# A change to a kernel

A Trainium2 kernel in raw Bass for eight cores. Each change is traced through the code before it is run; then its result is given, and at the end why.

## The inputs

From the reference program:

~~~python
D_MODEL = 4096
BATCH = 4
SEQ = 4096
DEPTH = 1
CHUNK = 64
N_META = 16
Q_BLOCK = 128
NEG_INF = -1e30
RMS_EPS = 1e-6
MIX_WIDTH = D_MODEL
DIFF_WIDTH = MIX_WIDTH // 2
MLA_WIDTH = MIX_WIDTH - DIFF_WIDTH
DIFF_HEAD_DIM = 128
DIFF_V_DIM = 2 * DIFF_HEAD_DIM
DIFF_HEADS = DIFF_WIDTH // DIFF_V_DIM
DIFF_QK_WIDTH = DIFF_HEADS * 2 * DIFF_HEAD_DIM
MLA_NOPE = 128
MLA_ROPE = 64
MLA_V_DIM = 128
MLA_HEADS = MLA_WIDTH // MLA_V_DIM
Q_LORA = 1536
KV_LORA = 512
ROPE_THETA = 10000.0
IN_SIZES = (DIFF_QK_WIDTH, DIFF_QK_WIDTH, DIFF_WIDTH, DIFF_WIDTH,
            Q_LORA, KV_LORA, MLA_ROPE, MLA_WIDTH)
IN_WIDTH = sum(IN_SIZES)
kernel_name = 'hybrid_diffattn_mla_meta_chunk_causal'
def setup_inputs(seed: int = 0) -> dict:
    key = jax.random.key(seed)
    ks = jax.random.split(key, 16)
    f32 = jnp.float32
    nrm = lambda k, shape, s: jax.random.normal(k, shape, f32) * s
    gain = lambda k, shape: 1.0 + 0.02 * jax.random.normal(k, shape, f32)
    return {
        'x': nrm(ks[0], (BATCH, SEQ, D_MODEL), 1.0),
        'meta_tokens': nrm(ks[1], (N_META, D_MODEL), 1.0),
        'norm_pre': gain(ks[2], (DEPTH, D_MODEL)),
        'w_in': nrm(ks[3], (DEPTH, D_MODEL, IN_WIDTH), D_MODEL ** -0.5),
        'diff_lambda_q1': nrm(ks[4], (DEPTH, DIFF_HEAD_DIM), 0.1),
        'diff_lambda_k1': nrm(ks[5], (DEPTH, DIFF_HEAD_DIM), 0.1),
        'diff_lambda_q2': nrm(ks[6], (DEPTH, DIFF_HEAD_DIM), 0.1),
        'diff_lambda_k2': nrm(ks[7], (DEPTH, DIFF_HEAD_DIM), 0.1),
        'diff_subln': gain(ks[8], (DEPTH, DIFF_V_DIM)),
        'mla_norm_q': gain(ks[9], (DEPTH, Q_LORA)),
        'mla_norm_kv': gain(ks[10], (DEPTH, KV_LORA)),
        'w_uq': nrm(ks[11], (DEPTH, Q_LORA, MLA_HEADS * (MLA_NOPE + MLA_ROPE)), Q_LORA ** -0.5),
        'w_ukv': nrm(ks[12], (DEPTH, KV_LORA, MLA_HEADS * (MLA_NOPE + MLA_V_DIM)), KV_LORA ** -0.5),
        'w_out': nrm(ks[13], (DEPTH, MIX_WIDTH, D_MODEL), MIX_WIDTH ** -0.5),
        'norm_post': gain(ks[14], (DEPTH, D_MODEL)),
    }
~~~

## The kernel

This version passes the check below. Parts that the changes do not touch are left out, as marked.

~~~python
from contextlib import ExitStack
import numpy as np
import concourse.bass as bass
import concourse.mybir as mybir
from concourse.bass_utils import run_bass_kernel_spmd
F32 = mybir.dt.float32
BF16 = mybir.dt.bfloat16
AF = mybir.ActivationFunctionType
ALU = mybir.AluOpType
AX = mybir.AxisListType
ENGS = ['pe', 'act', 'dve', 'pool', 'sp']
SEM_CAP = 12000
DEBUG = False
class T:
    __slots__ = ('name', 'w', 'r')
    def __init__(self, name=''):
        self.name = name
        self.w = None
        self.r = []
class Op:
    __slots__ = ('eng', 'fn', 'raw', 'oth', 'dma', 'key', 'sig', 'sem', 'val', 'name')
class Prog:
# ... lines 23 to 27 left out
    def add(self, eng, fn, reads=(), writes=(), dma=0, key=None, name='', ports=()):
        op = Op()
        op.eng, op.fn, op.dma, op.key, op.sig, op.name = eng, fn, dma, key, False, name
        op.sem = None
        op.val = 0
        raw, oth = set(), set()
        for t in reads:
            if t.w is not None:
                raw.add(t.w)
        for t in writes:
            if t.w is not None:
                oth.add(t.w)
            for r in t.r:
                oth.add(r)
        for t in reads:
            if not dma:
                t.r = [r for r in t.r if r.dma or r.eng != eng]
            t.r.append(op)
        for t in writes:
            t.w = op
            t.r = []
        for t in ports:
            if t.w is not None and t.w.eng != eng:
                oth.add(t.w)
            t.w = op
        raw.discard(op)
        oth.discard(op)
        op.raw, op.oth = raw, oth
        self.ops[eng].append(op)
        if dma:
            assert key is not None
            self.all_dma.append(op)
        else:
            self.last[eng] = op
        return op
    def barrier(self):
        deps = set(self.all_dma)
        for e in ENGS:
            if self.last[e] is not None:
# ... lines 67 to 75 left out
    def _needed(self, op):
        out = []
        for d in op.raw:
            if d.fn is None:
# ... lines 80 to 83 left out
        for d in op.oth:
            if d.fn is None:
# ... lines 86 to 90 left out
    def emit(self, stack):
        nc = self.nc
        need = {}
        for e in ENGS:
            for op in self.ops[e]:
                nd = self._needed(op)
                need[id(op)] = nd
# ... lines 98 to 100 left out
        def newsem(tag):
            nsem[0] += 1
            return stack.enter_context(nc.semaphore(f"s{nsem[0]}_{tag}"))
        keystate = {}
        for e in ENGS:
            cur = None
            cnt = 0
            for op in self.ops[e]:
                if op.fn is None:
                    continue
                if op.dma:
                    st = keystate.get(op.key)
                    if st is None or st[1] + 16 * op.dma > SEM_CAP:
# ... lines 114 to 118 left out
                elif op.sig:
                    if cur is None or cnt + 1 > SEM_CAP:
# ... lines 121 to 125 left out
        handles = {'pe': 'tensor', 'act': 'scalar', 'dve': 'vector', 'pool': 'gpsimd', 'sp': 'sync'}
        with nc.Block() as block:
            for e in ENGS:
                ops = self.ops[e]
                def body(eng, ops=ops):
                    waited = {}
                    for op in ops:
                        w = {}
                        for d in need[id(op)]:
# ... lines 135 to 141 left out
                        if op.fn is None:
# ... lines 143 to 150 left out
                        elif op.sig:
                            assert ins is not None, op.name
                            ins.then_inc(op.sem, 1)
                getattr(block, handles[e])(body)
class Arena:
# ... lines 156 to 161 left out
    def alloc(self, free_shape, dtype, name=''):
# ... lines 163 to 173 left out
        elif len(free_shape) == 3:
# ... lines 175 to 179 left out
    def at(self, lo, free_shape, dtype):
# ... lines 181 to 184 left out
        t = T()
        for a, b, o in self.recs:
            if a < lo + nbytes and lo < b:
                t.r += [r for r in list(o.r) + [o.w] if r is not None and r not in t.r]
        self.recs.append((lo, lo + nbytes, t))
        self.place[id(t)] = (lo, (nbytes + 63) // 64 * 64)
        return ap, t
    def flat(self, t, dtype):
        lo, n = self.place[id(t)]
# ... lines 194 to 202 left out
def heir(*olds):
    t = T()
    for o in olds:
        t.r += list(o.r) + ([o.w] if o.w is not None else [])
# ... lines 207 to 217 left out
NTOK = 4112
NOWN = 2048
INW = 12352
C_DQ, C_DK, C_DV, C_DG, C_CQ, C_CKV, C_KR, C_MG = 0, 2048, 4096, 6144, 8192, 9728, 10240, 10304
EPS = 1e-6
# ... lines 223 to 228 left out
def build_nc():
# ... lines 230 to 235 left out
    xT = din("xT", [8, 128, 32, 512])
# ... lines 237 to 243 left out
    gpre_d = din("gpre", [128, 32])
    gcq_d = din("gcq", [128, 12])
    gckv_d = din("gckv", [128, 4])
    gsub_d = din("gsub", [1, 256])
    gpost_d = din("gpost", [1, D])
    lam4_d = din("lam4", [4, 128])
    ident_d = din("ident", [128, 128])
    cosk_d = din("cosk", [128, NTOK])
    sink_d = din("sink", [128, NTOK])
# ... lines 253 to 267 left out
    MIX = dscr("MIX", [16, 128, 4096], BF16)
    CK = dscr("CK", [4, 128, NTOK], BF16)
    CQ = dscr("CQ", [12, 128, NOWN], BF16)
    UT = dscr("UT", [4, 128, 32, 512], BF16)
    RP = dscr("RP", [4, 512], F32)
    WOB = nc.dram_tensor("WOB", [16, 128, 8192], BF16, kind="Internal").ap()
    stack = ExitStack()
    with stack:
        arena_t = stack.enter_context(nc.sbuf_tensor("arena", [128, ARENA_BYTES // 4], F32))
        ps_t = stack.enter_context(nc.psum_tensor("ps", [128, 4096], F32))
        P = Prog(nc)
        bank = [ps_t[:, i * 512:(i + 1) * 512] for i in range(8)]
        Tb = [T(f"bank{i}") for i in range(8)]
        dram_T = {}
        def DT(*key):
            t = dram_T.get(key)
            if t is None:
                t = T(str(key))
                dram_T[key] = t
            return t
        A = Arena(arena_t[:], ARENA_BYTES)
        identf = A.alloc([128], F32)
        identb = A.alloc([128], BF16)
        onesb = A.alloc([128], BF16)
        onesf = A.alloc([128], F32)
        gpre = A.alloc([32], F32)
        gcq = A.alloc([12], F32)
        gckv = A.alloc([4], F32)
        gsubB = A.alloc([256], F32)
        lams = A.alloc([8], F32)
        epsc = A.alloc([1], F32)
# ... lines 299 to 315 stand in the diff
            identb=identb, onesb=onesb, Tc=Tc, neglam=neglam, Tlam=Tlam,
            abias_d=abias_d, b2d_d=b2d_d,
            QD=QD, KD=KD, VD=VD, GD=GD, QN=QN, QR=QR, KN=KN, KR=KR, VM=VM, GM=GM, MIX=MIX, w_out=w_out, WOB=WOB))
        cC['main'](const_base, left, keep)
        P.barrier()
        P.emit(stack)
        print("semaphores used:", P.nsem, "ops:", {e: len(P.ops[e]) for e in ENGS})
    return nc
def stage_a(nc, P, A, bank, Tb, DT, c):
# ... lines 325 to 331 stand in the diff
    umo = A.off
    uTm = A.alloc([32, 16], BF16)
    TuTm = T()
    so = A.off
    slab_raw = [A.alloc([8192], BF16, 'slab') for _ in range(3)]
    Tslab = [T() for _ in range(3)]
    ro = A.off
    Rpre = A.alloc([2064], F32)
    TRp = [T() for _ in range(5)]
    rtok = A.alloc([33], F32)
    Trt = [[T() for _ in range(5)] for _ in range(2)]
    xfp = [(A.alloc([512], F32), T()) for _ in range(6)]
    fp = Rot(xfp[0:3])
    acc = A.alloc([512], F32)
    Tacc = T()
    stb = Rot([(A.alloc([512], BF16), T()) for _ in range(4)])
    print("stage A arena bytes", A.off)
    mmb = Rot([0, 1, 2, 3, 4, 5, 6])
    SSB = 7
    sqb = [None]
    def lam_of():
        lamt, Tlt = fp.next()
        lamw, Tlw = fp.next()
        lams, Tlam = c['lams'], c['Tlam']
# ... lines 356 to 361 stand in the diff
            P.add('dve', lambda e, i=i: e.reduce_sum(out=lams[:, i:i + 1], in_=lw4[:, i, :], axis=AX.X), reads=[Tlw], writes=[Tlam])
            P.add('act', lambda e, i=i: e.activation(out=lams[:, 2 + i:3 + i], in_=lams[:, i:i + 1], func=AF.Exp), reads=[Tlam], writes=[Tlam])
        P.add('dve', lambda e: e.tensor_sub(out=lams[:, 4:5], in0=lams[:, 3:4], in1=lams[:, 2:3]), reads=[Tlam], writes=[Tlam])
        P.add('dve', lambda e: e.tensor_scalar_add(out=lams[:, 5:6], in0=lams[:, 4:5], scalar1=-0.2), reads=[Tlam], writes=[Tlam])
    def store(dst, src, srcT, dstTs):
        P.add('sp', lambda e: e.dma_start(out=dst, in_=src), reads=[srcT], writes=dstTs, dma=1, key=('st', id(srcT)))
    def rsqrt(dst, src, inv, rT, wT):
        P.add('act', lambda e: e.activation(out=dst, in_=src, func=AF.Ln, bias=epsc[:, 0:1], scale=inv), reads=rT + [Tc], writes=[wT])
        P.add('act', lambda e: e.activation(out=dst, in_=dst, func=AF.Exp, scale=-0.5), reads=[wT], writes=[wT])
    def rtok_of(phase, t, nblk, n, row, Trow):
        b = mmb.next()
        for i in range(nblk):
            nt = min(128, n)
            P.add('pe', lambda e, i=i, nt=nt: e.matmul(bank[b][0:nt, i:i + 1], lhsT=row[:, 128 * i:128 * i + nt], rhs=identf[:, 0:1], start=True, stop=True),
                  reads=[Trow, Tc], writes=[Tb[b]])
        c0 = 16 * phase + 4 * t if t < 4 else 32
        nt = min(128, n)
        P.add('dve', lambda e: e.tensor_copy(out=rtok[0:nt, c0:c0 + nblk], in_=bank[b][0:nt, 0:nblk]), reads=[Tb[b]], writes=[Trt[phase][t]])
    def prep(phase, t, bufs, lead, q):
        mt = 2 * t + phase
        xr = Rot(bufs)
        held = []
# ... lines 384 to 408 stand in the diff
        P.add('pe', lambda e: e.matmul(bank[SSB], lhsT=onesf, rhs=row, start=True, stop=True), reads=[Trow, Tc], writes=[Tb[SSB]])
        rsqrt(row, bank[SSB], 1.0 / D, [Tb[SSB]], Trow)
        for _ in range(3):
            yield
        rtok_of(phase, t, 4, 512, row, Trow)
        if phase == 1:
            P.add('sp', lambda e: e.dma_start(out=RP[t:t + 1, :], in_=row[0:1, :]), reads=[Trow], writes=[DT('RP', t)], dma=1, key='rp')
        yield
    def idle(n):
        for _ in range(n):
            yield
    def load_meta():
# ... lines 421 to 427 stand in the diff
            yield
        P.add('pe', lambda e: e.matmul(bank[SSB][:, 0:16], lhsT=onesf, rhs=Rpre[:, 2048:2064], start=True, stop=True), reads=[TRp[4], Tc], writes=[Tb[SSB]])
        rsqrt(Rpre[:, 2048:2064], bank[SSB][:, 0:16], 1.0 / D, [Tb[SSB]], TRp[4])
        for _ in range(6):
            yield
        rtok_of(0, 4, 1, 16, Rpre[:, 2048:2064], TRp[4])
        yield
    bg = [None]
    early = [None]
    after = [None]
    def tick():
        if bg[0] is not None:
            if next(bg[0], 'end') == 'end':
                bg[0] = None
    phase_ = [0]
    ticks_at = {15}
    def tile_of(t):
        ph = phase_[0]
        if t == 4:
            return dict(n=16, u=lambda k: uTm[:, k, :], Tu=lambda k: TuTm, R=Rpre[:, 2048:2064], TR=TRp[4], g0=0, rc=32, blks=[(0, 16)], Trt=Trt[0][4])
        return dict(n=512, u=lambda k: uT[:, t, k, :], Tu=lambda k: TuT[t][k], R=Rpre[:, 512 * t:512 * t + 512], TR=TRp[t], g0=16 + 1024 * t + 512 * ph, own0=512 * t,
                    rc=16 * ph + 4 * t, blks=[(128 * i, 128) for i in range(4)], Trt=Trt[ph][t])
    def mm_fm(ti, wv, Tw, col):
        b = mmb.next()
        n = ti['n']
        for k in range(32):
            P.add('pe', lambda e, k=k: e.matmul(bank[b][:, 0:n], lhsT=wv[:, k, col:col + 128], rhs=ti['u'](k), start=(k == 0), stop=(k == 31)),
                  reads=[Tw, ti['Tu'](k)], writes=[Tb[b]])
            if k in ticks_at:
                tick()
        return b
    def evac_scaled(b, ti, dst, dTs):
        n = ti['n']
        sb, Tsb = stb.next()
        P.add('dve', lambda e: e.tensor_tensor(out=sb[:, 0:n], in0=bank[b][:, 0:n], in1=ti['R'], op=ALU.mult), reads=[Tb[b], ti['TR']], writes=[Tsb])
        store(dst, sb[:, 0:n], Tsb, dTs)
    def job_fm(dst_fn):
        def run(t, buf, Tw):
            ti = tile_of(t)
            wv = buf.rearrange("p (k n) -> p k n", k=32)
            for blk in range(2):
                b = mm_fm(ti, wv, Tw, 128 * blk)
                if early[0] is not None and blk == 0:
                    next(early[0], None)
                dst, dTs = dst_fn(blk, ti)
                evac_scaled(b, ti, dst, dTs)
                tick()
        return run
    krt = []
    def kr_tables(ti):
# ... lines 478 to 485 stand in the diff
        n, g0 = ti['n'], ti['g0']
        wv = buf[:, 0:4096].rearrange("p (k n) -> p k n", k=32)
        b = mm_fm(ti, wv, Tw, 0)
        if not krt:
            kr_tables(ti)
        ck, Tck, sk, Tsk = krt.pop(0)
        if t < (4 if phase_[0] == 0 else 3):
            kr_tables(tile_of(t + 1))
        P.add('dve', lambda e: e.tensor_tensor(out=ck[:, 0:n], in0=ck[:, 0:n], in1=ti['R'], op=ALU.mult), reads=[Tck, ti['TR']], writes=[Tck])
        P.add('dve', lambda e: e.tensor_tensor(out=sk[:, 0:n], in0=sk[:, 0:n], in1=ti['R'], op=ALU.mult), reads=[Tsk, ti['TR']], writes=[Tsk])
        rotate(b, n, ck, Tck, sk, Tsk, KR[:, g0:g0 + n], [DT('KR', g0)])
        tick()
    def rotate(b, n, ck, Tck, sk, Tsk, dst, dTs, t1=None, Tt1=None):
        t2, Tt2 = fp.next()
        for q in range(4):
            s0, d0 = 32 * q, 32 * (q ^ 1)
            P.add('dve', lambda e, s0=s0, d0=d0: e.tensor_tensor(out=t2[d0:d0 + 32, 0:n], in0=bank[b][s0:s0 + 32, 0:n], in1=sk[s0:s0 + 32, 0:n], op=ALU.mult), reads=[Tb[b], Tsk], writes=[Tt2])
        if t1 is None:
            t1, Tt1 = ck, Tck
        P.add('dve', lambda e: e.tensor_tensor(out=t1[:, 0:n], in0=bank[b][:, 0:n], in1=ck[:, 0:n], op=ALU.mult), reads=[Tb[b], Tck], writes=[Tt1])
        sb, Tsb = stb.next()
        P.add('dve', lambda e: e.tensor_tensor(out=sb[:, 0:n], in0=t1[:, 0:n], in1=t2[:, 0:n], op=ALU.add), reads=[Tt1, Tt2], writes=[Tsb])
        store(dst, sb[:, 0:n], Tsb, dTs)
    def job_tm(kind, sl):
        def run(t, buf, Tw):
            ti = tile_of(t)
            wv = buf.rearrange("p (k n) -> p k n", k=32)
            for bi, (c0, nt) in enumerate(ti['blks']):
                b = mmb.next()
                for k in range(32):
                    P.add('pe', lambda e, k=k, c0=c0, nt=nt, b=b: e.matmul(bank[b][0:nt, 0:256], lhsT=ti['u'](k)[:, c0:c0 + nt], rhs=wv[:, k, :], start=(k == 0), stop=(k == 31)),
                          reads=[Tw, ti['Tu'](k)], writes=[Tb[b]])
                rc = ti['rc'] + bi
                if kind == 'v':
                    sb, Tsb = stb.next()
                    P.add('act', lambda e, nt=nt, rc=rc, sb=sb, b=b: e.activation(out=sb[0:nt, 0:256], in_=bank[b][0:nt, 0:256], func=AF.Copy, scale=rtok[0:nt, rc:rc + 1]),
                          reads=[Tb[b], ti['Trt']], writes=[Tsb])
                    g0 = ti['g0'] + c0
                    store(VD[g0:g0 + nt, sl * 256:(sl + 1) * 256], sb[0:nt, 0:256], Tsb, [DT('VD', g0, sl)])
                else:
                    sf, Tsf = fp.next()
# ... lines 527 to 533 stand in the diff
                if bi % 2 == 1 or nt < 128:
                    tick()
        return run
    def slabs_of(kv_only):
        out = []
        for sl in range(2):
            out.append(('w', C_CKV + 256 * sl, job_fm(lambda blk, ti, sl=sl: (CK[2 * sl + blk][:, ti['g0']:ti['g0'] + ti['n']], [DT('CK', ti['g0'], 2 * sl + blk)]))))
        for sl in range(8):
            out.append(('w', C_DK + 256 * sl, job_fm(lambda blk, ti, sl=sl: (KD[2 * sl + blk][:, ti['g0']:ti['g0'] + ti['n']], [DT('KD', ti['g0'], sl, blk)]))))
        for sl in range(8):
            out.append(('w', C_DV + 256 * sl, job_tm('v', sl)))
        out.insert(15, ('kr', 0, job_kr))
        if not kv_only:
            for sl in range(6):
                out.append(('w', C_CQ + 256 * sl, job_fm(lambda blk, ti, sl=sl: (CQ[2 * sl + blk][:, ti['own0']:ti['own0'] + 512], [DT('CQ', ti['own0'], 2 * sl + blk)]))))
# ... lines 549 to 558 left out
    def load_upto(n):
        while len(loaded) < min(n, len(every)):
            i = len(loaded)
            kind, c0, _ = every[i]
            buf, Tw = slab_raw[i % 3], Tslab[i % 3]
            if kind == 'kr':
                P.add('pool', lambda e, buf=buf: [e.dma_start(out=buf[:, 0:4096], in_=w_kr)], writes=[Tw], dma=1, key=('w', i % 3))
            else:
                P.add('pool', lambda e, buf=buf, c0=c0: [e.dma_start(out=buf[:, 2048 * j:2048 * j + 2048], in_=w_in[SLAB_OF[c0]][:, 2048 * j:2048 * j + 2048]) for j in range(4)],
                      reads=[after[0]] if after[0] is not None else [], writes=[Tw], dma=4, key=('w', i % 3))
            loaded.append((buf, Tw))
    def run_slab(i, t):
        buf, Tw = loaded[i]
        every[i][2](t, buf, Tw)
    nX = len(X)
# ... lines 574 to 598 stand in the diff
    bg[0] = chain(*[g for t in range(4) for g in (prep(1, t, xfp[3:6], 2, 'sp'), idle(5), stats(1, t))])
    for i in range(3, nX - 2):
        load_upto(i + 3)
        if every[i][0] == 'kr':
            while bg[0] is not None:
                tick()
            fp.items = xfp
        for t in range(5):
            run_slab(i, t)
    load_upto(nX + 1)
    while bg[0] is not None:
        tick()
    for t in [4, 0, 1, 2, 3]:
        for i in (nX - 2, nX - 1):
            run_slab(i, t)
        if t < 4:
            for j in range(4):
                P.add('sp', lambda e, t=t, j=j: e.dma_start(out=uT[:, t, 8 * j:8 * j + 8, :], in_=UT[t][:, 8 * j:8 * j + 8, :]), reads=[DT('UT', t, k) for k in range(8 * j, 8 * j + 8)],
                      writes=TuT[t][8 * j:8 * j + 8], dma=1, key=('ut', t, j))
            P.add('sp', lambda e, t=t: e.dma_start(out=Rpre[:, 512 * t:512 * t + 512], in_=RP[t:t + 1, :].partition_broadcast(128)), reads=[DT('RP', t)], writes=[TRp[t]], dma=1, key=('rpl', t))
    phase_[0] = 1
    fp.items = xfp
    nE = len(every)
    for i in range(nX, nE - 2):
        load_upto(i + 3)
        for t in range(4):
            run_slab(i, t)
    load_upto(nE)
# ... lines 627 to 633 left out
    Traw = [heir(Tkv) for _ in range(2)]
    Tnrm = [heir(Tkv) for _ in range(2)]
# ... lines 636 to 641 left out
    def load_raw(raw_, Traw_, n, src, srcTs):
        P.add('sp', lambda e: e.dma_start(out=raw_[:, :, 0:n], in_=src), reads=srcTs, writes=[Traw_], dma=1, key=('raw', id(Traw_)))
    def norm_tile(raw_, Traw_, nrm_, Tnrm_, KC_, n, gain, inv, next_load):
        sq, Tsq = None, None
        for k in range(KC_ + 1):
            if k > 0:
                P.add('pe', lambda e, k=k, sq=sq: e.matmul(bank[SSB][:, 0:n], lhsT=onesb, rhs=sq[:, 0:n], start=(k == 1), stop=(k == KC_)), reads=[Tsq, Tc], writes=[Tb[SSB]])
# ... lines 649 to 652 left out
        rsqrt(acc[:, 0:n], bank[SSB][:, 0:n], inv, [Tb[SSB]], Tacc)
        yield
        yield
        for k in range(KC_):
            P.add('dve', lambda e, k=k: e.scalar_tensor_tensor(out=nrm_[:, k, 0:n], in0=raw_[:, k, 0:n], scalar=gain[:, k:k + 1], in1=acc[:, 0:n], op0=ALU.mult, op1=ALU.mult),
                  reads=[Traw_, Tacc, Tc], writes=[Tnrm_])
# ... lines 659 to 662 left out
    def kv_load(j):
        if j < len(kvt):
            g0, n = kvt[j]
            load_raw(raw[j % 2], Traw[j % 2], n, CK[:, :, g0:g0 + n].rearrange("c p t -> p c t"), [DT('CK', g0, k) for k in range(4)])
    def kv_prep(j):
        g0, n = kvt[j]
        return norm_tile(raw[j % 2], Traw[j % 2], nrm[j % 2], Tnrm[j % 2], 4, n, gckv, 1.0 / 512, lambda: kv_load(j + 2))
    kv_load(0)
    kv_load(1)
    wkv, Twkv = uT[:, 0].rearrange("p k t -> p (k t)").rearrange("p (k n) -> p k n", k=4), heir()
    uflat = uT.rearrange("p a k t -> p (a k t)")
    wq = uflat[:, 16384:16384 + 36864].rearrange("p (k n) -> p k n", k=12)
    Twq = []
    def load_wq(rT):
        j = len(Twq) // 3
        lo = 16384 + 9216 * j
        t = heir(*[x for a in range(lo // 16384, (lo + 9215) // 16384 + 1) for x in TuT[a]])
        Twq.extend([t] * 3)
        P.add('pool', lambda e: e.dma_start(out=wq[:, 3 * j:3 * j + 3, :], in_=w_uq[:, 9216 * j:9216 * j + 9216].rearrange("p (k n) -> p k n", k=3)), reads=rT, writes=[t], dma=1, key=('wq', j))
    for t in range(4):
        if t == 1:
            bg[0] = kv_prep(0)
        for i in (nE - 2, nE - 1):
            run_slab(i, t)
        if t == 0:
            Twkv = heir(*TuT[0])
            P.add('pool', lambda e: [e.dma_start(out=wkv[:, k, :], in_=w_ukv[:, 4096 * k:4096 * k + 4096]) for k in range(4)], writes=[Twkv], dma=4, key='wkv')
        elif t == 1:
            load_wq([])
    while bg[0] is not None:
# ... lines 693 to 695 left out
    def q_load(t):
        if t < 4:
            load_raw(qraw[t % 2], Tqraw[t % 2], 512, CQ[:, :, 512 * t:512 * t + 512].rearrange("c p t -> p c t"), [DT('CQ', 512 * t, k) for k in range(12)])
# ... lines 699 to 703 left out
    Tqnrm = [heir(*TuT[3]) for _ in range(2)]
    def q_prep(t):
        return norm_tile(qraw[t % 2], Tqraw[t % 2], qnrm[t % 2], Tqnrm[t % 2], 12, 512, gcq, 1.0 / 1536, lambda: q_load(t + 2))
    for j, (g0, n) in enumerate(kvt):
        bg[0] = kv_prep(j + 1) if j + 1 < len(kvt) else q_prep(0)
# ... lines 709 to 713 left out
        def kn(h, cn=cn, Tcn=Tcn, n=n, g0=g0):
# ... lines 715 to 718 left out
            sb, Tsb = stb.next()
            P.add('dve', lambda e: e.tensor_copy(out=sb[:, 0:n], in_=bank[b][:, 0:n]), reads=[Tb[b]], writes=[Tsb])
            store(KN[h][:, g0:g0 + n], sb[:, 0:n], Tsb, [DT('KN', h, g0)])
            tick()
        def vm(c0, g, cn=cn, Tcn=Tcn, n=n, g0=g0):
# ... lines 724 to 728 left out
            sb, Tsb = stb.next()
            P.add('act', lambda e: e.activation(out=sb[0:nt, :], in_=bank[b][0:nt, :], func=AF.Copy), reads=[Tb[b]], writes=[Tsb])
            store(VM[g0 + c0:g0 + c0 + nt, 512 * g:512 * g + 512], sb[0:nt, :], Tsb, [DT('VM', g0 + c0, g)])
# ... lines 732 to 737 left out
        while bg[0] is not None:
            tick()
    for t in range(4):
        if t < 3:
            bg[0] = q_prep(t + 1)
# ... lines 743 to 745 left out
        for h in range(16):
# ... lines 747 to 750 left out
            sb, Tsb = stb.next()
            P.add('act', lambda e, b=b, sb=sb: e.activation(out=sb, in_=bank[b], func=AF.Copy), reads=[Tb[b]], writes=[Tsb])
            store(QN[h][:, 512 * t:512 * t + 512], sb, Tsb, [DT('QN', h, t)])
            tick()
            if h % 2 == 1:
                pair = h // 2
                if pair == 0:
                    P.add('sp', lambda e, t=t: e.dma_start(out=cq_, in_=c['cosq_d'][:, 512 * t:512 * t + 512]), writes=[Tcq_], dma=1, key='cq')
                    P.add('sp', lambda e, t=t: e.dma_start(out=sq_, in_=c['sinq_d'][:, 512 * t:512 * t + 512]), writes=[Tsq_], dma=1, key='sq')
# ... lines 760 to 765 left out
        while bg[0] is not None:
# ... lines 767 to 774 left out
    A.note(umo, 1024, TuTm)
    A.note(so + 16384 * free[0], 16384, *Traw, *Tnrm)
    A.note(ro, A.off - ro, *[t for _, t in sqb[0].items], *[t for _, t in ropeq], *TRp, *Trt[0], *Trt[1], *[t for _, t in xfp], Tacc, *[t for _, t in stb.items[0:4]])
    return dict(early0=(uo, uo + 32768), main=(uo + 32768, so), qraw0=(so + 16384 * free[1], so + 16384 * free[1] + 12288), qraw0b=(so + 16384 * free[1] + 12288, so + 16384 * free[1] + 16384),
                qraw1=(so + 16384 * free[2], so + 16384 * free[2] + 16384), early1=(so + 16384 * free[0], so + 16384 * free[0] + 16384), rest=(ro, A.nbytes))
def stage_b(nc, P, A, bank, Tb, DT, hl, cC, c):
    identb, Tc, neglam, Tlam = c['identb'], c['Tc'], c['neglam'], c['Tlam']
    QD, KD, VD, GD, QN, QR, KN, KR, VM, GM, MIX = (c[k] for k in ['QD', 'KD', 'VD', 'GD', 'QN', 'QR', 'KN', 'KR', 'VM', 'GM', 'MIX'])
# ... lines 783 to 801 left out
    for _ in range(2):
# ... lines 803 to 807 left out
    QRb = Rot([fit([NOWN], BF16) for _ in range(2)])
    KTb, Vb, QTb = Rot(Ks), Rot(Vs), Rot(Qs)
    PT = Rot([fit([512], BF16) for _ in range(8)])
    Of = Rot([fit([256], F32) for _ in range(8)])
    Ob16 = Rot([fit([256], BF16) for _ in range(6)])
    sqj, Tsqj = fit([256], F32)
    rr = Rot([fit([4], F32) for _ in range(6)])
    ss = Rot([fit([4], F32) for _ in range(4)])
    gate = Rot([fit([2, 256], F32) for _ in range(5)])
    mst = Rot([fit([512], BF16) for _ in range(3)])
    epsc, Tep = fit([1], F32)
    kvt = [(0, 16)] + [(16 + 512 * i, 512) for i in range(8)]
    blks = [0] + [16 + 128 * i for i in range(32)]
    def load_tables():
        P.add('pool', lambda e: e.dma_start(out=abias, in_=c['abias_d']), writes=[Tab], dma=1, key='tb1')
        P.add('pool', lambda e: e.dma_start(out=b2d, in_=c['b2d_d']), writes=[Tb2], dma=1, key='tb3')
        P.add('dve', lambda e: e.memset(epsc, EPS), writes=[Tep])
    def load_kr():
        for buf, Tk, k in ((KRT, Tkr, 'tb4'), (KRT2, Tkr2, 'tb6')):
            P.add('pool', lambda e, buf=buf: e.dma_start(out=buf, in_=KR), reads=[DT('KR', g0) for g0, _ in kvt], writes=[Tk], dma=1, key=k)
# ... lines 828 to 833 left out
    def load_kt(src, rT):
        buf, Tk = KTb.next()
        P.add('pool', lambda e: e.dma_start(out=buf, in_=src), reads=rT, writes=[Tk], dma=1, key=('kt', id(Tk)))
        return buf, Tk
    def load_qt(src, rot, rT):
        buf, Tq = rot.next()
        P.add('pool', lambda e: e.dma_start(out=buf, in_=src), reads=rT, writes=[Tq], dma=1, key=('qt', id(Tq)))
        return buf, Tq
    def load_v(src, col0, parts, rT):
        vb, vm, Tv = Vb.next()
        n = 256 // parts
        s3 = src[16:NTOK, col0:col0 + 256].rearrange("(n p) e -> p n e", p=128)
# ... lines 846 to 850 left out
        def fn(e):
            ins = []
            for i in range(parts):
                o = i * (VP // 2)
                ins += [e.dma_start(out=vb[:, 16 * k:16 * k + 16, o:o + n], in_=s3[:, 16 * k:16 * k + 16, i * n:(i + 1) * n]) for k in range(2)]
                ins.append(e.dma_start(out=vm[0:16, o:o + n], in_=src[0:16, col0 + i * n:col0 + (i + 1) * n]))
            return ins
        P.add('pool', fn, reads=rT, writes=[Tv], dma=3 * parts, key=('v', id(Tv)))
        return vb, vm, Tv
    tiles = []
    def make_unit(src, hb, scale, G, mid_fin, end_fin, pre=None):
        mla = hb is None
        E = 128 if mla else 256
        seq = [(None, None)] + [(p, w) for p in range(2 * G + 2) for w in range(2)]
        for idx, (p, own) in enumerate(seq):
            first = idx == 0
            if p is None:
                k0, nk, mt = 0, 16, 0
            else:
                mt = 1 + 8 * (p // 4) + (p % 4) + 4 * own
                k0, nk = 16 + 128 * (mt - 1), 128
            qbs = [1] if p == 2 * G + 1 else [0, 1]
            mask_qb = p - 2 * G if (p is not None and p >= 2 * G) else None
            st = {}
            def qk(st=st, k0=k0, nk=nk, qbs=qbs, mask_qb=mask_qb, own=own):
# ... lines 876 to 879 left out
                for m in range(2):
                    KT, Tk, QT, Tq = src['K'][m] + src['Q'][m]
                    steps = [(KT[:, k0:k0 + nk], QT[:, 256 * G + q0:256 * G + 256], [Tk, Tq], q0, 256)]
                    if mla:
                        QRT, Tqr = src['QR']
                        steps.append(((KRT if m == 0 else KRT2)[:, k0:k0 + nk], QRT[:, 256 * G + q0:256 * G + 256], [Tkr if m == 0 else Tkr2, Tqr], q0, 256))
                    if mask_qb is not None:
                        if not own:
                            tabs = [17]
                        elif mla:
# ... lines 890 to 892 left out
                        for tb_ in tabs:
                            steps.append((identb, b2d[:, tb_ * 128:(tb_ + 1) * 128], [Tb2, Tc], 128 * mask_qb, 128 * mask_qb + 128))
# ... lines 895 to 897 left out
            def ex(st=st, nk=nk, qbs=qbs, mt=mt):
# ... lines 899 to 905 left out
                elif hb == 0:
# ... lines 907 to 909 left out
                for qs, col in segs:
# ... lines 911 to 914 left out
                    if col is None:
                        P.add('act', lambda e, o_=o_, i_=i_: e.activation(out=o_, in_=i_, func=AF.Exp, scale=scale), reads=[Tb[sbk]], writes=[Tpt])
                    else:
                        ci_ = (G * 33 + mt) * 9 + col
                        P.add('act', lambda e, o_=o_, i_=i_, ci_=ci_: e.activation(out=o_, in_=i_, func=AF.Exp, bias=abias[0:nk, ci_:ci_ + 1], scale=scale),
                              reads=[Tb[sbk], Tab], writes=[Tpt])
            def pv(qb, st=st, nk=nk, mt=mt, first=first, p=p, own=own):
                pt, Tpt = st['pt'], st['Tpt']
                vb, vm, Tv = src['V']
                if True:
                    last = p == 2 * G + qb and own == 1
                    for m in range(2):
                        o = m * (VP // 2) if mla else 0
                        rhs = vm[0:16, o:o + E + 1] if mt == 0 else vb[:, mt - 1, o:o + E + 1]
# ... lines 929 to 933 left out
            elif p == 2 * G + 1 and own == 1:
                post[1] = end_fin
            tiles.append(dict(qk=qk, ex=ex, pv=pv, qbs=qbs, post=post, pre=(pre if first else None)))
    def load_gate(src, G, col0, kind):
        g, Tg = gate.next()
        sv = src[256 * G:256 * G + 256, col0:col0 + 256].rearrange("(b p) e -> p b e", p=128)
        P.add('sp', lambda e: e.dma_start(out=g, in_=sv), reads=[DT(kind, 256 * G + 128 * i, col0 // 256) for i in range(2)], writes=[Tg], dma=1, key=('g', id(Tg)))
        return g, Tg
    def transposes(us, row0, G):
        pb = bank[TB].bitcast(BF16)
        for qb in range(2):
            ob, Tob = us['ob'][qb]
            for eh in range(2):
                P.add('pe', lambda e, ob=ob, eh=eh, qb=qb: e.transpose(out=pb[:, qb * 256 + eh * 128:qb * 256 + eh * 128 + 128], in_=ob[:, eh * 128:eh * 128 + 128], identity=identb),
                      reads=[Tob, Tc], writes=[Tb[TB]])
        ms, Tms = mst.next()
        P.add('dve', lambda e: e.tensor_copy(out=ms, in_=pb[:, 0:512]), reads=[Tb[TB]], writes=[Tms])
        dst = MIX[2 * G:2 * G + 2].rearrange("b p n -> p b n")[:, :, 128 * row0:128 * row0 + 256]
        P.add('sp', lambda e: e.dma_start(out=dst, in_=ms.rearrange("p (b n) -> p b n", b=2)), reads=[Tms], writes=[DT('MIX', row0, G)], dma=1, key=('ms', id(Tms)))
# ... lines 953 to 956 left out
    def unit_pre(u):
        def pre():
# ... lines 959 to 961 left out
            if u == 122:
                i = KTb.i % 4
                room = [Ks[i], Ks[(i + 1) % 4], Vs[Vb.i % 2]]
                cC['early'](room, (wost, Twost))
# ... lines 966 to 968 left out
    for h in range(8):
        src = {}
        def pre_d(h=h, src=src):
            src['K'] = [load_kt(KD[2 * h + m], [DT('KD', g0, h, m) for g0, _ in kvt]) for m in range(2)]
            src['Q'] = [load_qt(QD[2 * h + m], QTb, [DT('QD', 512 * t, h, m) for t in range(4)]) for m in range(2)]
            src['V'] = load_v(VD, h * 256, 1, [DT('VD', g0, h) for g0 in blks])
# ... lines 975 to 981 left out
        for G in range(8):
            us = {'o': {}, 'ob': {}}
            def fin(qb, us=us, h=h, G=G):
# ... lines 985 to 993 left out
                P.add('dve', lambda e: e.tensor_scalar(out=o, in0=bank[b1][:, 0:256], scalar1=r[:, 1:2], scalar2=neglam, op0=ALU.mult, op1=ALU.mult), reads=[Tb[b1], Tr, Tlam], writes=[To])
                P.add('dve', lambda e: e.scalar_tensor_tensor(out=o, in0=bank[b0][:, 0:256], scalar=r[:, 0:1], in1=o, op0=ALU.mult, op1=ALU.add), reads=[Tb[b0], Tr, To], writes=[To])
                P.add('dve', lambda e: e.tensor_tensor(out=sqj, in0=o, in1=o, op=ALU.mult), reads=[To], writes=[Tsqj])
                P.add('dve', lambda e: e.reduce_sum(out=sst[:, qb:qb + 1], in_=sqj, axis=AX.X), reads=[Tsqj], writes=[Tss])
            def rs(us=us):
                sst, Tss = us['ss']
                P.add('act', lambda e: e.activation(out=sst[:, 0:2], in_=sst[:, 0:2], func=AF.Ln, bias=epsc[:, 0:1], scale=1.0 / 256), reads=[Tss, Tep], writes=[Tss])
                P.add('act', lambda e: e.activation(out=sst[:, 2:4], in_=sst[:, 0:2], func=AF.Exp, scale=-0.5), reads=[Tss], writes=[Tss])
            def gated(us=us):
                sst, Tss = us['ss']
                g, Tg = us['g']
                for qb in range(2):
# ... lines 1006 to 1008 left out
                    P.add('dve', lambda e, qb=qb, o=o, ob=ob: e.scalar_tensor_tensor(out=ob, in0=o, scalar=sst[:, 2 + qb:3 + qb], in1=g[:, qb, :], op0=ALU.mult, op1=ALU.mult),
                          reads=[To, Tss, Tg], writes=[Tob])
# ... lines 1011 to 1016 left out
            gates.append(lambda us=us, h=h, G=G: us.update(g=load_gate(GD, G, h * 256, 'dg')))
            make_unit(src, h, sc_d, G, mid, end, pre=unit_pre(h * 8 + G))
    for hp in range(8):
        src = {}
        def pre_m(hp=hp, src=src):
            src['K'] = [load_kt(KN[2 * hp + m], [DT('KN', 2 * hp + m, g0) for g0, _ in kvt]) for m in range(2)]
            src['Q'] = [load_qt(QN[2 * hp + m], QTb, [DT('QN', 2 * hp + m, t) for t in range(4)]) for m in range(2)]
            src['QR'] = load_qt(QR[hp], QRb, [DT('QR', hp, t) for t in range(4)])
            src['V'] = load_v(VM, hp * 256, 2, [DT('VM', g0, hp // 2) for g0 in blks])
# ... lines 1026 to 1028 left out
        for G in range(8):
            us = {'ob': {}}
            def fin(qb, us=us, hp=hp, G=G):
                g, Tg = us['g']
# ... lines 1033 to 1038 left out
                for m in range(2):
                    bk = OB[2 * qb + m]
                    P.add('dve', lambda e, m=m, bk=bk: e.scalar_tensor_tensor(out=ob[:, 128 * m:128 * m + 128], in0=bank[bk][:, 0:128], scalar=r[:, m:m + 1], in1=g[:, qb, 128 * m:128 * m + 128], op0=ALU.mult, op1=ALU.mult),
                          reads=[Tb[bk], Tr, Tg], writes=[Tob])
# ... lines 1043 to 1048 left out
            gates.append(lambda us=us, hp=hp, G=G: us.update(g=load_gate(GM, G, hp * 256, 'mg')))
            make_unit(src, None, sc_m, G, mid, end, pre=unit_pre(64 + hp * 8 + G))
# ... lines 1051 to 1058 left out
    def start(t):
        if t['pre'] is not None:
            t['pre']()
        t['qk']()
    def run_pv(i, qb):
        t = tiles[i]
        t['pv'](qb)
        if t['post'][qb] is not None:
# ... lines 1067 to 1089 left out
    return [f for _, f in deferred], [A.place[id(t)] for _, t in (Ob16.items[(Ob16.i - 1) % 6], Ob16.items[(Ob16.i - 2) % 6], mst.items[mst.i % 3])]
def stage_c(nc, P, A, bank, Tb, DT, c):
# ... lines 1092 to 1094 left out
    def load_mix(slot, tb, part):
        m, Tm = mixs[slot]
        a, b = (0, NR) if part == 0 else (NR, 32)
        P.add('sp', lambda e: e.dma_start(out=m[:, a:b, :], in_=MIX[tb][:, 128 * a:128 * b].rearrange("p (k t) -> p k t", k=b - a)), reads=[DT('MIX', r, tb // 2) for r in range(a, b, 2)], writes=[Tm[part]], dma=1, key=('mix', slot, part))
# ... lines 1099 to 1101 left out
    def early(room, wost):
# ... lines 1103 to 1105 left out
        taken.append(A.place[id(wost[1])])
        for buf in room:
            flat = buf[0] if len(buf) == 2 else A.flat(buf[-1], BF16)
            taken.append(A.place[id(buf[-1])])
# ... lines 1110 to 1117 left out
    def main(base, extra, keep):
# ... lines 1119 to 1128 left out
        Y = [[fit([512], F32) for _ in range(8)] for _ in range(4)]
        gp = [fit([512], F32) for _ in range(8)]
        xr = Rot([fit([512], F32) for _ in range(8)])
        junk, Tjunk = fit([256], BF16)
        ssy = [fit([16], F32) for _ in range(4)]
        rsy = [fit([2], F32) for _ in range(4)]
        print("stage C room left", sum(b - a for a, b in holes))
        mmb = Rot([0, 1, 2, 3, 4, 5, 6])
        P.add('act', lambda e: [e.dma_start(out=gp[i][0], in_=gpost_d[:, 512 * i:512 * i + 512].partition_broadcast(128)) for i in range(8)], writes=[g[1] for g in gp], dma=8, key='gp')
# ... lines 1138 to 1150 left out
        def load_x(tb, i):
            x, Tx = xr.next()
            P.add('act', lambda e: e.dma_start(out=x, in_=xo[128 * tb:128 * tb + 128, 512 * i:512 * i + 512]), writes=[Tx], dma=1, key=('xr', id(Tx)))
            return x, Tx
        def scale_of(slot):
# ... lines 1156 to 1158 left out
            P.add('dve', lambda e: e.tensor_scalar(out=r[:, 0:1], in0=r[:, 0:1], scalar1=1.0 / D, scalar2=EPS, op0=ALU.mult, op1=ALU.add), reads=[Tr], writes=[Tr])
            P.add('act', lambda e: e.activation(out=r[:, 0:1], in_=r[:, 0:1], func=AF.Sqrt), reads=[Tr], writes=[Tr])
            P.add('dve', lambda e: e.reciprocal(out=r[:, 1:2], in_=r[:, 0:1]), reads=[Tr], writes=[Tr])
        def final(slot, i, xt):
# ... lines 1163 to 1165 left out
            P.add('dve', lambda e: e.scalar_tensor_tensor(out=y, in0=y, scalar=r[:, 1:2], in1=gp[i][0], op0=ALU.mult, op1=ALU.mult), reads=[Ty, Tr, gp[i][1]], writes=[Ty])
# ... lines 1167 to 1215 left out
    return dict(early=early, late=late, main=main)
def _tables(par):
# ... lines 1218 to 1249 left out
    sd, sm = np.float32(128.0 ** -0.5), np.float32(192.0 ** -0.5)
# ... lines 1251 to 1262 left out
def make_in_maps(x, meta_tokens, norm_pre, w_in, diff_lambda_q1, diff_lambda_k1, diff_lambda_q2, diff_lambda_k2,
# ... lines 1264 to 1270 left out
    shared = dict(
# ... lines 1272 to 1275 left out
        gpre=_colmajor(norm_pre[0], 32), gcq=_colmajor(mla_norm_q[0], 12), gckv=_colmajor(mla_norm_kv[0], 4),
        gsub=f(diff_subln)[0:1], gpost=f(norm_post)[0:1],
# ... lines 1278 to 1307 left out
~~~

## The check

Each version is built for the chip and then run in the instruction-level simulator with its race detector on. The run must end, and the outputs must be finite and agree with the reference within bounds. A version can fail by a data race, a semaphore race, a deadlock, NaN or inf, wrong values, a read of memory that it has not written, or a refusal by the build. The simulator fills memory that was never written with NaN and refuses most reads of bytes that still belong to an earlier tile.

## Change 1, to the kernel above

~~~diff
--- before.py
+++ after.py
@@ -299,17 +299,18 @@
         Tc = T("consts")
         Tlam = T("lam")
         const_base = A.off
-        P.add('sp', lambda e: [e.dma_start(out=dst, in_=src) for dst, src in ((gpre, gpre_d), (identf, ident_d), (gcq, gcq_d), (gckv, gckv_d), (gsubB, gsub_d.partition_broadcast(128)))],
-              writes=[Tc], dma=5, key='c')
-        P.add('dve', lambda e: e.tensor_copy(out=identb, in_=identf), reads=[Tc], writes=[Tc])
-        P.add('dve', lambda e: e.memset(onesb, 1.0), writes=[Tc])
-        P.add('dve', lambda e: e.memset(onesf, 1.0), writes=[Tc])
-        P.add('dve', lambda e: e.memset(epsc, EPS), writes=[Tc])
-        P.add('dve', lambda e: e.tensor_scalar_mul(out=gsubB, in0=gsubB, scalar1=0.8), reads=[Tc], writes=[Tc])
+        Tg, Tgs = T("gain"), T("gsub")
+        P.add('sp', lambda e: e.dma_start(out=gpre, in_=gpre_d), writes=[Tg], dma=1, key='g0')
+        P.add('act', lambda e: [e.dma_start(out=dst, in_=src) for dst, src in ((identf, ident_d), (gcq, gcq_d), (gckv, gckv_d))], writes=[Tc], dma=3, key='c')
+        def consts():
+            P.add('dve', lambda e: e.tensor_copy(out=identb, in_=identf), reads=[Tc], writes=[Tc])
+            P.add('dve', lambda e: e.memset(onesb, 1.0), writes=[Tc])
+            P.add('dve', lambda e: e.memset(onesf, 1.0), writes=[Tc])
+            P.add('dve', lambda e: e.memset(epsc, EPS), writes=[Tc])
         neglam = lams[:, 5:6]
         holes = stage_a(nc, P, A, bank, Tb, DT, dict(
             xT=xT, xTm=xTm, w_in=w_in, w_kr=w_kr, w_uq=w_uq, w_ukv=w_ukv, KD=KD, VD=VD, GD=GD, QD=QD, QN=QN, QR=QR, KN=KN, KR=KR, VM=VM, GM=GM,
-            CK=CK, CQ=CQ, UT=UT, RP=RP, epsc=epsc, onesb=onesb, onesf=onesf, identf=identf, gpre=gpre, gcq=gcq, gckv=gckv, gsubB=gsubB, Tc=Tc,
+            CK=CK, CQ=CQ, UT=UT, RP=RP, epsc=epsc, onesb=onesb, onesf=onesf, identf=identf, gpre=gpre, gcq=gcq, gckv=gckv, gsubB=gsubB, Tc=Tc, Tg=Tg, Tgs=Tgs, consts=consts, gsub_d=gsub_d,
             lams=lams, Tlam=Tlam, lam4_d=lam4_d, cosk_d=cosk_d, sink_d=sink_d, cosq_d=cosq_d, sinq_d=sinq_d))
         cC = stage_c(nc, P, A, bank, Tb, DT, dict(MIX=MIX, xo=xo, gpost_d=gpost_d, out_d=out_d, WOB=WOB))
         left, keep = stage_b(nc, P, A, bank, Tb, DT, holes, cC, dict(ps=ps_t[:],
@@ -325,7 +326,7 @@
     xT, xTm, w_in, w_kr, w_uq, w_ukv = c['xT'], c['xTm'], c['w_in'], c['w_kr'], c['w_uq'], c['w_ukv']
     KD, VD, GD, QD, QN, QR, KN, KR, VM, GM = (c[k] for k in ['KD', 'VD', 'GD', 'QD', 'QN', 'QR', 'KN', 'KR', 'VM', 'GM'])
     CK, CQ, UT, RP = c['CK'], c['CQ'], c['UT'], c['RP']
-    epsc, onesb, onesf, identf, gpre, gcq, gckv, gsubB, Tc = (c[k] for k in ['epsc', 'onesb', 'onesf', 'identf', 'gpre', 'gcq', 'gckv', 'gsubB', 'Tc'])
+    epsc, onesb, onesf, identf, gpre, gcq, gckv, gsubB, Tc, Tg, Tgs = (c[k] for k in ['epsc', 'onesb', 'onesf', 'identf', 'gpre', 'gcq', 'gckv', 'gsubB', 'Tc', 'Tg', 'Tgs'])
     uo = A.off
     uT = A.alloc([4, 32, 512], BF16, 'uT')
     TuT = [[T() for _ in range(32)] for _ in range(4)]
@@ -356,6 +357,8 @@
         lt4 = lamt.rearrange("p (a b) -> p a b", a=4)
         lw4 = lamw.rearrange("p (a b) -> p a b", a=4)
         P.add('sp', lambda e: [e.dma_start(out=lt4[:, i, :], in_=c['lam4_d'][i:i + 1, :].partition_broadcast(128)) for i in range(4)], writes=[Tlt], dma=4, key='lam')
+        P.add('sp', lambda e: e.dma_start(out=gsubB, in_=c['gsub_d'].partition_broadcast(128)), writes=[Tgs], dma=1, key='gs')
+        P.add('dve', lambda e: e.tensor_scalar_mul(out=gsubB, in0=gsubB, scalar1=0.8), reads=[Tgs], writes=[Tgs])
         P.add('dve', lambda e: e.memset(lams, 0.0), writes=[Tlam])
         for i in range(2):
             P.add('dve', lambda e, i=i: e.tensor_mul(out=lw4[:, i, :], in0=lt4[:, 2 * i, :], in1=lt4[:, 2 * i + 1, :]), reads=[Tlt], writes=[Tlw])
@@ -384,25 +387,36 @@
         sm, Tsm = (Rpre[:, 512 * t:512 * t + 512], TRp[t]) if phase == 0 else (acc, Tacc)
         def load(k):
             xa, Txa = xr.next()
-            P.add(q, lambda e: e.dma_start(out=xa, in_=xT[mt][:, k, :]), writes=[Txa], dma=1, key=('x', id(Txa)))
+            P.add(q, lambda e: e.dma_start(out=xa, in_=xT[mt][:, k, :]), writes=[Txa], dma=1, key=('x', q, id(Txa)))
             held.append((xa, Txa))
         for k in range(lead):
             load(k)
+        owed = [None]
+        def add():
+            if owed[0] is not None:
+                xa, Txa = owed[0]
+                P.add('dve', lambda e, xa=xa: e.tensor_tensor(out=sm, in0=sm, in1=xa, op=ALU.add), reads=[Txa, Tsm], writes=[Tsm])
+                owed[0] = None
         for k in range(32):
             if k + lead < 32:
                 load(k + lead)
             xa, Txa = held.pop(0)
-            if phase == 0:
-                P.add('act', lambda e, xa=xa, k=k: e.activation(out=uT[:, t, k, :], in_=xa, func=AF.Copy, scale=gpre[:, k:k + 1]), reads=[Txa, Tc], writes=[TuT[t][k]])
+            if mt == 0 and k % 2 == 1:
+                P.add('dve', lambda e, xa=xa, k=k: e.tensor_scalar_mul(out=uT[:, t, k, :], in0=xa, scalar1=gpre[:, k:k + 1]), reads=[Txa, Tg], writes=[TuT[t][k]])
+            elif phase == 0:
+                P.add('act', lambda e, xa=xa, k=k: e.activation(out=uT[:, t, k, :], in_=xa, func=AF.Copy, scale=gpre[:, k:k + 1]), reads=[Txa, Tg], writes=[TuT[t][k]])
             else:
                 sb, Tsb = stb.next()
-                P.add('dve', lambda e, xa=xa, sb=sb, k=k: e.tensor_scalar_mul(out=sb, in0=xa, scalar1=gpre[:, k:k + 1]), reads=[Txa, Tc], writes=[Tsb])
+                P.add('dve', lambda e, xa=xa, sb=sb, k=k: e.tensor_scalar_mul(out=sb, in0=xa, scalar1=gpre[:, k:k + 1]), reads=[Txa, Tg], writes=[Tsb])
                 store(UT[t][:, k, :], sb, Tsb, [DT('UT', t, k)])
             if k == 0:
                 P.add('act', lambda e, xa=xa: e.activation(out=sm, in_=xa, func=AF.Square), reads=[Txa], writes=[Tsm])
             else:
                 P.add('act', lambda e, xa=xa: e.activation(out=xa, in_=xa, func=AF.Square), reads=[Txa], writes=[Txa])
-                P.add('dve', lambda e, xa=xa: e.tensor_tensor(out=sm, in0=sm, in1=xa, op=ALU.add), reads=[Txa, Tsm], writes=[Tsm])
+                add()
+                owed[0] = (xa, Txa)
+                if mt > 0 or k == 31:
+                    add()
             yield
     def stats(phase, t):
         row, Trow = (Rpre[:, 512 * t:512 * t + 512], TRp[t]) if phase == 0 else (acc, Tacc)
@@ -421,7 +435,7 @@
         P.add('sp', lambda e: e.dma_start(out=acc, in_=xTm), writes=[Tacc], dma=1, key='xm')
     def prep_meta():
         x3 = acc.rearrange("p (k t) -> p k t", k=32)
-        P.add('dve', lambda e: e.tensor_tensor(out=uTm, in0=x3, in1=gpre.unsqueeze(2).to_broadcast([128, 32, 16]), op=ALU.mult), reads=[Tacc, Tc], writes=[TuTm])
+        P.add('dve', lambda e: e.tensor_tensor(out=uTm, in0=x3, in1=gpre.unsqueeze(2).to_broadcast([128, 32, 16]), op=ALU.mult), reads=[Tacc, Tg], writes=[TuTm])
         P.add('act', lambda e: e.activation(out=acc, in_=acc, func=AF.Square), reads=[Tacc], writes=[Tacc])
         P.add('dve', lambda e: e.reduce_sum(out=Rpre[:, 2048:2064], in_=acc.rearrange("p (k t) -> p t k", k=32), axis=AX.X), reads=[Tacc], writes=[TRp[4]])
         for _ in range(6):
@@ -478,8 +492,8 @@
         n, g0 = ti['n'], ti['g0']
         ck, Tck = fp.next()
         sk, Tsk = fp.next()
-        P.add('sp', lambda e: e.dma_start(out=ck[:, 0:n], in_=c['cosk_d'][:, g0:g0 + n]), writes=[Tck], dma=1, key=('x', id(Tck)))
-        P.add('sp', lambda e: e.dma_start(out=sk[:, 0:n], in_=c['sink_d'][:, g0:g0 + n]), writes=[Tsk], dma=1, key=('x', id(Tsk)))
+        P.add('sp', lambda e: e.dma_start(out=ck[:, 0:n], in_=c['cosk_d'][:, g0:g0 + n]), writes=[Tck], dma=1, key=('x', 'sp', id(Tck)))
+        P.add('sp', lambda e: e.dma_start(out=sk[:, 0:n], in_=c['sink_d'][:, g0:g0 + n]), writes=[Tsk], dma=1, key=('x', 'sp', id(Tsk)))
         krt.append((ck, Tck, sk, Tsk))
     def job_kr(t, buf, Tw):
         ti = tile_of(t)
@@ -527,7 +541,7 @@
                     P.add('act', lambda e, rc=rc, sf=sf, b=b: e.activation(out=sf[:, 0:256], in_=bank[b][:, 0:256], func=AF.Silu, scale=rtok[:, rc:rc + 1]),
                           reads=[Tb[b], ti['Trt']], writes=[Tsf])
                     if kind == 'dg':
-                        P.add('dve', lambda e, sf=sf: e.tensor_tensor(out=sf[:, 0:256], in0=sf[:, 0:256], in1=gsubB, op=ALU.mult), reads=[Tsf, Tc], writes=[Tsf])
+                        P.add('dve', lambda e, sf=sf: e.tensor_tensor(out=sf[:, 0:256], in0=sf[:, 0:256], in1=gsubB, op=ALU.mult), reads=[Tsf, Tgs], writes=[Tsf])
                     o0 = ti['own0'] + c0
                     dst = GD if kind == 'dg' else GM
                     store(dst[o0:o0 + 128, sl * 256:(sl + 1) * 256], sf[:, 0:256], Tsf, [DT(kind, o0, sl)])
@@ -574,25 +588,35 @@
     def chain(*gens):
         for g in gens:
             yield from g
-    load_upto(1)
-    load_meta()
-    for _ in prep(0, 0, xfp, 4, 'act'):
-        pass
-    after[0] = TuT[0][16]
-    load_upto(3)
-    after[0] = None
-    ticks_at.clear()
-    ticks_at.update((4, 9, 14, 19, 24, 29))
-    for t in range(5):
-        if t < 4:
-            early[0] = stats(0, t)
-            bg[0] = prep(0, t + 1, xfp, 4, 'act') if t < 3 else prep_meta()
-        for i in range(3):
-            run_slab(i, t)
+    def drain():
         for gen in (early, bg):
             while gen[0] is not None:
                 if next(gen[0], 'end') == 'end':
                     gen[0] = None
+    load_upto(1)
+    for _ in prep(0, 0, xfp, 4, 'sp'):
+        pass
+    c['consts']()
+    load_meta()
+    for i, k in ((2, 22), (3, 31)):
+        after[0] = TuT[0][k]
+        load_upto(i)
+    after[0] = None
+    ticks_at.clear()
+    ticks_at.update((4, 9, 14, 19, 24, 29))
+    for t in range(3):
+        early[0] = stats(0, t)
+        bg[0] = prep(0, t + 1, xfp, 4, 'act') if t != 1 else chain(prep(0, 2, xfp, 4, 'act'), prep_meta())
+        for i in range(3):
+            run_slab(i, t)
+        drain()
+    early[0] = stats(0, 3)
+    for i in range(3):
+        for t in (3, 4):
+            run_slab(i, t)
+        if i < 2:
+            load_upto(4 + i)
+    drain()
     ticks_at.clear()
     ticks_at.add(15)
     lam_of()
~~~

### Trace

1. The hunks in order.
 - `build_nc`: the five-part SP load under `Tc` splits. `gpre` goes on SP under `Tg` (key `g0`); `identf`, `gcq`, `gckv` go on ACT under `Tc` (`dma=3`, key `c`). The identity cast and three memsets move into `consts()`. The `gsubB` scale leaves. The dict gains `Tg`, `Tgs`, `consts`, `gsub_d`.
 - `stage_a` unpack: two names added.
 - `lam_of`: `gsubB` is loaded and scaled under `Tgs`, key `gs`.
 - `prep`: key becomes `('x', q, id(Txa))`; additions into `sm` lag by one step for `mt == 0`; odd `k` of tile 0 is scaled on DVE; gain reads move to `Tg`.
 - `prep_meta`: gain read moves to `Tg`.
 - `kr_tables`: key gains `'sp'`.
 - `job_tm`: `gsubB` read moves to `Tgs`.
 - Driver: tile 0 loads on SP; `consts()` and `load_meta()` follow it; `after` uses chunks 22 and 31; `prep_meta` moves to `t == 1`; slabs 0 to 2 run over tiles (3, 4) slab by slab with two early weight loads; `drain()` is factored out.

2. Does any reader of a `Tc` buffer come before `consts()`? Between the ACT load and `c['consts']()` only `load_upto(1)` and `prep(0, 0, xfp, 4, 'sp')` are added. That prep reads `gpre` under `Tg`, whose writer is the `g0` DMA, first on SP. It uses neither `onesf` nor `epsc`. Outside `consts()`, the first `onesf`, `epsc` and `identf` readers are in `stats(0, 0)` and `rtok_of`, created later. Their `Tc.w` is the `epsc` memset on DVE. Behind it on that same FIFO engine sits `tensor_copy` with `reads=[Tc]`, which waits for the full 48 counts of the ACT DMAs. So `gcq` and `gckv` are covered transitively as well.

3. Is `gsubB` written before its readers? Its `Tgs` DMA and in-place multiply are added in `lam_of()`. The driver calls that after the first three slabs, and the `dg` slabs come only with the `not kv_only` lists, behind it. The multiply reads `Tgs`, so it waits for 16; gate multiplies read `Tgs` whose writer is that multiply. The old `Tc` load no longer touches these bytes.

4. The lagging add: can a buffer be overwritten before its square is added? There are six buffers and lead 4.
 - k=0: loads chunk 4 into slot 4; Square writes `sm`; nothing owed.
 - k=1: loads chunk 5 into slot 5; Square in place in slot 1; `add()` finds nothing; chunk 1 is owed.
 - k=2: loads chunk 6 into slot 0, whose last readers were the chunk 0 scale and Square. `add()` adds chunk 1.
 - k=3: loads chunk 7 into slot 1. The add of chunk 1 was recorded at k=2, so it is in `Txa.r` and enters `oth`.
 - k=16: loads chunk 20 into slot 2, last held by chunk 14, added at k=15.
 - k=31: adds 30, then owes 31, and `k == 31` flushes it.
 Chunks 1 to 31 are each added once. For `mt > 0` the add follows at once, as before. The lambda binds `xa=xa` before `owed[0]` is cleared.

5. Odd `k` on DVE: `tensor_scalar_mul` reads fp32 SBUF with a `[128, 1]` fp32 scalar and writes bf16 SBUF, which VectorE may do. The following ACT Square overwrites `xa`. Its `oth` contains the DVE reader, so it waits. PE reads of `uT[:, 0, k]` go through `TuT[0][k]`, whose writer is ACT or DVE per chunk. No shared T hides one engine behind the other.

6. Could the split between queues confuse semaphores? `emit` assigns key values engine by engine, with ACT before SP. Under one key, the SP loads of tile 0 would receive values above the later ACT loads. With `('x', q, id)` each semaphore has one issuing engine: ACT for tiles 1 to 3 of phase 0, SP for tile 0, phase 1 and `kr_tables`. Successive loads in a slot wait for its Square or add, which itself waited for the previous load. The Trainium skill's DMA page warns that two DMAs in flight on one semaphore can fill each other's count. Here the earlier one has always completed. About eight semaphores are added; the total cannot be formed from the printed lines.

7. Does the moved issue order deadlock? ACT at iteration k of tile 1 waits to load slot (k-2)%6 for a DVE add that waits for an older ACT Square. SP in tile 0 waits likewise for older work. Each dependency points to an op added earlier, and queues keep that order, so no cycle forms.

8. `after`: `load_upto(2)` gives slab 1 a read of `TuT[0][22]`, and `load_upto(3)` gives slab 2 a read of `TuT[0][31]`. Both writers already exist. Slabs 1 and 2 land in buffers 1 and 2, each unused before.

9. `load_meta` now follows prep 0; phase 0 prep uses `Rpre` for `sm`, so `acc` is free. In `t == 1` the chain runs prep 2 and then `prep_meta`, completed by `drain()`. Hence `uTm`, `Rpre[:, 2048:2064]` and rtok column 32 exist before tile 4. Its SSB matmul and those of `stats` are ordered by `Tb[7]`; its rtok matmul takes another bank from `mmb`, leaving the accumulating bank alone. Phase 1 prep takes `acc` only after `prep_meta`'s tracked reads.

10. Tile 3: is `R` ready when evacuated? Slab 0, tile 3, block 0 runs `mm_fm`, then `next(early[0], None)`, whose first step emits the ones matmul and `rsqrt` into `Rpre[:, 1536:2048]`; `evac_scaled` follows. Six such `next` calls occur over tiles 3 and 4, the fourth emits rtok, and `drain()` finishes. A token-major job among slabs 0 to 2 would need rtok sooner. `slabs_of` puts two CKV and then DK there; the list assembly for `every` is left out.

11. Early weight loads: after i=0 over (3, 4), `load_upto(4)` puts slab 3 in buffer 0, all five tiles of slab 0 having been added. After i=1, `load_upto(5)` refills buffer 1. At i=3, `load_upto(6)` refills buffer 2 after slab 2. Each DMA writes `Tslab`, so it waits for the matmul readers, and no slab is overwritten before its last use.

12. Weighing: no certain fault was met. The riskiest new access is the SP load into a slot whose square is added one step late, closed by `add()` at k-1 preceding `load(k + lead)` at k. What remains open is the unseen semaphore total and the hidden slab list. The forecast is that the run ends with correct values.

Verdict before the run: it passes the check (chance of passing: 90 in 100).

### Result

The version passed the check.

## Why change 1 passed

A near version deadlocked:

~~~text
DeadlockException: Deadlock detected!
simulate(): machine quiescent with 5 timeline(s) still parked — deadlock:
  Core 0: ACT waits for SP, SP waits for ACT.
  Core 0: ACT is stuck at I-60007 (EventSemaphore, just before kernel.py:406): s4_d (Sem103) is 16 and must be >= 304. SP I-81726 (DMACopy, kernel.py:389) would add 16, but comes 2 instructions after I-81724, where SP is stuck; 23 more instructions would add to it. What other engines have yet to add would bring it only to 112, and what ACT would add comes after this wait.
[cut]
~~~

From that version to this one (the hunks that bear on the fault; 2 others are left out):

~~~diff
--- before.py
+++ after.py
@@ -387,5 +388,5 @@
         def load(k):
             xa, Txa = xr.next()
-            P.add(q, lambda e: e.dma_start(out=xa, in_=xT[mt][:, k, :]), writes=[Txa], dma=1, key=('x', id(Txa)))
+            P.add(q, lambda e: e.dma_start(out=xa, in_=xT[mt][:, k, :]), writes=[Txa], dma=1, key=('x', q, id(Txa)))
             held.append((xa, Txa))
         for k in range(lead):
@@ -492,6 +493,6 @@
         ck, Tck = fp.next()
         sk, Tsk = fp.next()
-        P.add('sp', lambda e: e.dma_start(out=ck[:, 0:n], in_=c['cosk_d'][:, g0:g0 + n]), writes=[Tck], dma=1, key=('x', id(Tck)))
-        P.add('sp', lambda e: e.dma_start(out=sk[:, 0:n], in_=c['sink_d'][:, g0:g0 + n]), writes=[Tsk], dma=1, key=('x', id(Tsk)))
+        P.add('sp', lambda e: e.dma_start(out=ck[:, 0:n], in_=c['cosk_d'][:, g0:g0 + n]), writes=[Tck], dma=1, key=('x', 'sp', id(Tck)))
+        P.add('sp', lambda e: e.dma_start(out=sk[:, 0:n], in_=c['sink_d'][:, g0:g0 + n]), writes=[Tsk], dma=1, key=('x', 'sp', id(Tsk)))
         krt.append((ck, Tck, sk, Tsk))
     def job_kr(t, buf, Tw):
~~~

The easiest place to break was tile 0 of `prep`, now loaded by SP into the same six `xfp` buffers that ACT fills for tiles 1 to 3. The code decides: `emit` numbers each key's semaphore with `for e in ENGS`, ACT before SP, whatever the order of execution.

In the near version both engines used `('x', id(Txa))`. Each `prep` starts a new `Rot`, so 32 chunks give buffers 0 and 1 six loads each. Three ACT tiles make 18 loads, or 288. SP's first load into such a buffer, the earliest in the program, therefore got 304. The message shows ACT waiting for 304 at 16: that SP load had landed, and the ACT loads counted below it come after the wait. SP in turn waited for ACT; likely it needed a buffer released by the stuck ACT read (the message does not name the buffer).

`key=('x', q, id(Txa))` gives every semaphore one issuing engine, so its numbering follows that engine's own order; `kr_tables` joins the SP key. In the kernel before the change the key was shared too, but all phase 0 preps loaded on ACT and SP's uses came later, so numbering and execution agreed.

On a chip. No chip run of this version is shown, and a pass in the simulator leaves that open.

The trace in hindsight. The forecast was right. Step 6 decided it: "the SP loads of tile 0 would receive values above the later ACT loads", which the near version's 304 confirms.

One slip: step 2 puts `tensor_copy` "Behind it on that same FIFO engine"; `consts()` adds it first, ahead of the `epsc` memset, as the conclusion there needs.

Step 7's cycle argument holds only together with step 6, since the near version deadlocked through its semaphore values.

The recounts in steps 4, 10 and 11 agree with the code. Step 6's semaphore total and step 10's slab list rested on left-out lines; the pass settles both for this build and simulator run.

To carry over. When a load moves to another engine while keeping its semaphore key, check whether wait values are numbered in the order in which those engines' loads execute; here `emit` numbers them engine by engine.
